# A change to a kernel

A Trainium2 kernel in raw Bass. Each change is traced through the code before it is run; then its result is given, and at the end why.

## The inputs

From the reference program:

~~~python
D_MODEL = 1024
BATCH = 1
SEQ = 512
DEPTH = 2
GRID_W = 64
CTX_LEN = 256
N_EVEN = (DEPTH + 1) // 2
N_ODD = DEPTH // 2
EPS = 1e-6
ROPE_THETA = 10000.0
CONV_K = 5
Q_BLOCK = 128
DN_HEADS = 8
DN_DK = 128
DN_DV = 128
DN_CHUNK = 64
SSD_HEADS = 16
SSD_HEAD_DIM = 64
SSD_GROUPS = 2
SSD_STATE = 128
SSD_CHUNK = 128
SSD_INNER = SSD_HEADS * SSD_HEAD_DIM
DA_HEADS = 8
DA_DIM = 64
MLA_HEADS = 8
MLA_Q_RANK = 512
MLA_KV_RANK = 256
MLA_NOPE = 128
MLA_ROPE = 64
MLA_V = 128
FFN_HIDDEN = ((8 * D_MODEL + 3 * 256 - 1) // (3 * 256)) * 256
DN_QK = DN_HEADS * DN_DK
DN_VW = DN_HEADS * DN_DV
SSD_BC = SSD_GROUPS * SSD_STATE
EV_CONV = 2 * DN_QK + DN_VW + SSD_INNER + 2 * SSD_BC
EV_GATE = DN_VW + SSD_INNER
EV_SMALL = 4 * DN_HEADS + 2 * SSD_HEADS
EV_IN = EV_CONV + EV_GATE + EV_SMALL
EV_CONV_SPLITS = [DN_QK, 2 * DN_QK, 2 * DN_QK + DN_VW, 2 * DN_QK + DN_VW + SSD_INNER, 2 * DN_QK + DN_VW + SSD_INNER + SSD_BC]
EV_MIX = DN_VW + SSD_INNER
DA_QK = DA_HEADS * 2 * DA_DIM
~~~

The reference program's inputs, by name, type and shape:

~~~text
x: float32 [1, 512, 1024]
c: float32 [1, 1024]
ctx: float32 [1, 256, 1024]
c_ctx: float32 [1024]
ada_w: float32 [2, 1024, 6144]
ada_b: float32 [2, 6144]
norm_mix: float32 [2, 1024]
norm_ffn: float32 [2, 1024]
ffn_w_in: float32 [2, 1024, 5632]
ffn_w_out: float32 [2, 2816, 1024]
ev_w_in: float32 [1, 1024, 6720]
ev_conv_w: float32 [1, 5, 4608]
ev_conv_b: float32 [1, 4608]
dn_a_log: float32 [1, 2, 8]
dn_dt_bias: float32 [1, 2, 8]
dn_norm: float32 [1, 128]
ssd_a_log: float32 [1, 2, 16]
ssd_dt_bias: float32 [1, 2, 16]
ssd_d: float32 [1, 16]
ssd_norm: float32 [1, 1024]
ev_w_out: float32 [1, 2048, 1024]
od_w_in: float32 [1, 1024, 3904]
da_q_norm: float32 [1, 64]
da_k_norm: float32 [1, 64]
da_lambda: float32 [1, 4, 64]
da_sub_norm: float32 [1, 128]
mla_q_a_norm: float32 [1, 512]
mla_w_uq: float32 [1, 512, 1536]
mla_kv_a_norm: float32 [1, 256]
mla_w_ukv: float32 [1, 256, 2048]
mla_q_norm: float32 [1, 192]
mla_k_norm: float32 [1, 192]
od_w_out: float32 [1, 2048, 1024]
~~~

## The kernel

This version passes the check below. Parts that the changes do not touch are left out, as marked.

~~~python
import math
from contextlib import ExitStack
import numpy as np
import concourse.bass as bass
from concourse import mybir
P = 128
D = 1024
KD = D // P
LAT = 512
CTX = 256
T = LAT + CTX
HALF = T // 2
# ... lines 13 to 69 left out
ADA_FIRST = 8
# ... lines 71 to 76 left out
def constants():
# ... lines 78 to 93 left out
    for r in range(P):
        axis = (r % 64) // 32
        pos = (t // GRID_W if axis == 0 else t % GRID_W).astype(np.float32)
        ang = pos * inv[r % 16]
        out[r, C_COS:C_COS + LAT] = np.cos(ang)
        out[r, C_SIN:C_SIN + LAT] = np.sin(ang) if r % 32 >= 16 else -np.sin(ang)
    return out
def schedule():
    table, slab, use, chunk = {}, 0, 0, 0
    stages = [("in0", 26, 1), ("out0", 8, 0)]
    for layer in (0, 1):
        if layer:
            stages += [("qk1", 8, 1), ("lat1", 4, 1), ("dv1", 4, 1), ("uq1", 6, 1), ("ukv1", 8, 1), ("out1", 8, 0)]
        for g, n in enumerate(GROUPS[layer]):
# ... lines 108 to 117 stand in the diff
INTRA = (4, 5, 0, 3, 1, 2)
SITEMS = ((0, 4), (0, 5), (1, 4), (1, 5), (0, 0), (0, 3), (0, 1), (0, 2), (1, 0), (1, 3), (1, 1), (1, 2))
SUNITS = {0: (0, 0), 1: (0, 1), 2: (1, 0), 3: (1, 1), 4: (0, 2), 6: (0, 3), 7: (0, 4), 8: (0, 5), 9: (1, 2), 10: (1, 3), 11: (1, 4),
          12: (1, 5)}
SFIN = {2: ((0, 4),), 3: ((0, 5),), 4: ((1, 4),), 5: ((1, 5),), 8: ((0, 1),), 9: ((0, 2),), 10: ((0, 0),), 11: ((0, 3),),
        12: ((1, 1), (1, 2)), 13: ((1, 3), (1, 0))}
HALVES = {1: ((0, LAT), (LAT, T)), 2: ((0, LAT), (LAT, T)), 3: ((0, CTX), (CTX, LAT))}
WHOLE = {1: 6, 2: 4, 3: 6}
SQUARED = {r: [(k, (0, 1)) for k in range(WHOLE[r])] + [(k, (x,)) for x in range(2) for k in range(WHOLE[r], KD)] for r in (1, 2, 3)}
SQUARED0 = {r: sum(len(SQUARED[x]) for x in range(1, r)) for r in (1, 2, 3)}
# ... lines 128 to 130 left out
NORM_OF = {1: (0, 3, V_NFFN), 2: (1, 0, V_NMIX + 8), 3: (1, 3, V_NFFN + 8)}
# ... lines 132 to 149 left out
def small_vectors(a):
    v = np.zeros((P, SMALL), np.float32)
    def put(col, src):
        src = np.asarray(src).reshape(-1, P)
        v[:, col:col + src.shape[0]] = src.T
# ... lines 155 to 168 left out
    for col, src in ((V_DAQ, a["da_q_norm"]), (V_DAK, a["da_k_norm"]),
                     (V_MQR, a["mla_q_norm"][:, P:P + 64]), (V_MKR, a["mla_k_norm"][:, P:P + 64])):
        put(col, np.concatenate([src.reshape(-1)] * 2))
        put(V_SWAP + (V_DAQ, V_DAK, V_MQR, V_MKR).index(col), np.concatenate([src.reshape(-1)] * 2)[np.arange(P) ^ 16])
    for k in range(CONV_K):
        put(V_TAP + P * (k // 3) + 36 * (k % 3), a["ev_conv_w"][0, k])
    v[0:64, V_LAM:V_LAM + 4] = a["da_lambda"][0].T
    v[:, 512:528] = a["dn_dt_bias"].reshape(1, 16)
    v[:, 528:560] = a["ssd_dt_bias"].reshape(1, 32)
    v[:, 560:576] = a["dn_a_log"].reshape(1, 16)
    v[:, 576:608] = a["ssd_a_log"].reshape(1, 32)
    for j in range(4):
        v[32 * j, 608] = v[32 * j + 1, 609] = 1.0
# ... lines 182 to 188 stand in the diff
    def by_row(w):
        return np.asarray(w).reshape(-1, P, w.shape[-1]).transpose(1, 0, 2)
    def cols(name, w, n, width):
        for s in range(n):
            put(S[name][0] + s, w[:, :, width * s:width * s + width])
    w0, w1 = by_row(a["ev_w_in"][0]), by_row(a["od_w_in"][0])
    cols("in0", w0, 26, 256)
    cols("out0", by_row(a["ev_w_out"][0]), 8, P)
    cols("out1", by_row(a["od_w_out"][0]), 8, P)
    for layer in range(2):
        fi, fo = by_row(a["ffn_w_in"][layer]).reshape(P, KD, 2, HIDDEN), by_row(a["ffn_w_out"][layer])
        for g, n in enumerate(GROUPS[layer]):
            c0 = sum(GROUPS[layer][:g])
            for s in range(n):
                put(S[f"fi{layer}{g}"][0] + s, fi[:, :, :, P * (c0 + s):P * (c0 + s + 1)])
            cols(f"fo{layer}{g}", fo[:, c0:c0 + n], 4, 256)
    cols("qk1", w1, 8, 256)
    cols("dv1", w1[:, :, 2048:3072], 4, 256)
    cols("lat1", w1[:, :, 3072:3840], 3, 256)
    put(S["lat1"][0] + 3, np.repeat(w1[:, :, None, 3840:3904], 2, axis=2))
# ... lines 209 to 216 stand in the diff
    gate[:, :, 0:64] = w0[:, :, EV_MAIN:EV_IN]
    return out, gate.reshape(P, KD * P)
def ada_blocks(w):
    l0 = np.asarray(w[0]).reshape(KD, P, 6 * D).transpose(1, 0, 2)
    out = np.empty((48, P, KD, 256), np.float32)
# ... lines 222 to 224 left out
    rows = np.asarray(w).transpose(0, 2, 1).reshape(48, 2, P, D).transpose(0, 2, 1, 3)
# ... lines 226 to 228 left out
def build(nc, a, out, scr):
# ... lines 230 to 232 left out
    S = schedule()
    whole = ExitStack()
    table = {}
    def sig(name):
        name = SHARED[name][0] if name in SHARED else name
        if name not in table:
            table[name] = whole.enter_context(nc.semaphore(name))
        return table[name]
# ... lines 241 to 244 left out
    with whole:
# ... lines 246 to 282 left out
        Wh = [tile(gemm, f"Wh{j}", [2048], f32r) for j in range(2)]
        Wl = [tile(gemm, f"Wl{j}", [2048], f32r) for j in range(2)]
# ... lines 285 to 368 left out
        def place(name, kb, shape, dt=f32):
            with ExitStack() as st:
                if kb:
                    tile(st, f"{name}_at", [int(256 * kb)])
                return tile(st, name, shape, dt)
# ... lines 374 to 390 left out
        G0h, G0l = place("G0h", 80, [4, T], f32r), place("G0l", 92, [4, T], f32r)
        Tb = [tuple(place(f"T{n}{j}", 104 + 12 * j + 6 * x, [4, HALF], f32r) for x, n in enumerate("hl")) for j in range(3)]
        sg, hd, adl = place("sg", 140, [T]), place("hd", 143, [T]), place("adl", 146, [2, D])
        first_sum, gate_sum, up_sum = place("first_sum", 154, [HALF])[:, :], gone[:, 0:HALF], gone[:, HALF:T]
        junk = place("junk", 140, [D])[:, :]
        weight_sums = {1: place("sum1", 30, [512])[:, :], 3: place("sum3", 14, [512])[:, :], 6: gone[:, T:T + 512]}
        spare = [place(f"spare{j}", kb, [2, HALF])[:, :, :] for j, kb in enumerate((86, 89, 98, 101))]
        sx = [xT[:, 4 * g:4 * g + 4, :] for g in range(2)]
        sflat = raws[:, :, :].rearrange("p a n -> p (a n)")
        gz = [place(f"gz{j}", 146.5 + 3 * j, [T]) for j in range(2)]
        sB, sC = ([sflat[:, 2048 * x + g * T:2048 * x + (g + 1) * T] for g in range(2)] for x in range(2))
        das, dak, mkh, mkl, mqh, mql, mrs = ([place(f"{n}{j}", at + (b0, b1)[j], shape, f32r) for j in range(2)] for n, at, b0, b1, shape in (
            ("das", 0, 64, 81, [2, LAT]), ("dak", 8, 64, 81, [2, T]), ("mkh", 0, 2, 95, [T]), ("mkl", 3, 2, 95, [T]),
            ("mqh", 0, 10, 101, [LAT]), ("mql", 2, 10, 101, [LAT]), ("mrs", 4, 10, 101, [LAT])))
        krh, krl = place("krh", 26, [T], f32r), place("krl", 29, [T], f32r)
        av, mv = [place("av0", 18, [T]), place("av1", 138, [T])], [place("mv0", 21, [T]), place("mv1", 78, [T])]
        uqh = [place(f"uqh{j}", 148 + 3 * j, [T], f32r) for j in range(2)]
        uql = place("uql", 116.5, [T], f32r)
        ones_r, blk_r = place("ones_r", 154, [P], f32r), place("blk_r", 154.5, [P], f32r)
        prb = [place(f"prb{j}", 120 + 6 * j, [2, T]) for j in range(3)]
        pT = [place(f"pT{j}", 109 + 2 * j, [4, P]) for j in range(4)]
        stats = place("stat", 146, [24])
        stat = [stats[:, 8 * j:8 * j + 8] for j in range(3)]
        def phase_begin(eng, k):
# ... lines 415 to 430 left out
        def wide(t, k=KD, w=256):
            return t[:, 0:k * w].rearrange("p (k n) -> p k n", k=k)
        def load_slab(sp, n, i):
            w = width(n, i)
            sp.wait_ge(sig("slab_lo"), 2 * i + n + 1)
            for x in range(2):
                h = slice(x * w // 2, (x + 1) * w // 2)
                src = a["slabs"][n + 2 * i, :, h] if type(i) is int else \
                    a["slabs"][ds(2 * i + n, 1), :, h].rearrange("a p n -> p (a n)")
                sp.dma_start(raw[n % 2][:, h], src).then_inc(sig(f"slab_in{n % 2}"), 16)
        def width(n, i):
# ... lines 442 to 449 stand in the diff
                        return 256 * m
            return 2048
        def hi_slab(act, n, i, before=None):
            w = width(n, i)
            act.wait_ge(sig(f"slab_in{n % 2}"), 32 * i + 32 * (n // 2 + 1))
            if before is not None:
                act.wait_ge(sig("gemm_done"), before)
            nc.scalar.activation(Wh[n % 2][:, 0:w], raw[n % 2][:, 0:w], ACT.Copy).then_inc(sig("slab_hi"), 1)
# ... lines 458 to 465 left out
        def product(pe, pair, use, lhs, rhs, k, w, m=P, order=None, ready=None, cols=None, done="gemm_done", span=None):
# ... lines 467 to 478 left out
            return last.then_inc(sig(done), 1) if done else last
# ... lines 480 to 483 left out
        def pe_wide(pe, name, k, hh, hl, w, ready=None, r=None):
            n0, ns, u0, c0 = S[name]
            def halves():
                slab_ready(pe, n0, 0)
                lw, ll = wide(Wh[n0 % 2], k), wide(Wl[n0 % 2], k)
                for x in range(2):
                    for cc in range(2):
# ... lines 491 to 496 left out
                        product(pe, cc, None if x else u0, lambda c: (lw[:, c, cc * P:(cc + 1) * P], ll[:, c, cc * P:(cc + 1) * P]),
                                lambda c, t0, t1: (hh[:, c, t0:t1], hl[:, c, t0:t1]), k, w, ready=arrived,
                                cols=((t0 // 512, t0 % 512, t0, t1),), done="gemm_done" if x else None)
            def body(i, last, slabs=(0, 1)):
                for jj in slabs:
# ... lines 502 to 504 left out
                    for cc in range(2):
                        lw, ll = wide(Wh[slot], k), wide(Wl[slot], k)
# ... lines 507 to 524 left out
        def pe_out(pe, name, r, tokens, w, order=None, arrived=None):
            n0, ns, u0, c0 = S[name]
            def chunk(k, j, **more):
                lw, ll = wide(Wh[(n0 + k) % 2], 16, P), wide(Wl[(n0 + k) % 2], 16, P)
# ... lines 529 to 542 left out
            for x in range(2):
                for k in (6, 7):
                    if x == 0:
                        slab_ready(pe, n0 + k, 0)
                    chunk(k, 6 + 2 * x + k - 6, use=None if x else u0 + k // 2,
                          cols=((x, 0) + HALVES[r][x],), done="gemm_done" if x else "lat_done")
# ... lines 549 to 553 left out
        def first_mixed(pe, k, s0, s1):
            n0, ns, u0, c0 = S["out0"]
            lw, ll = wide(Wh[(n0 + k) % 2], 16, P), wide(Wl[(n0 + k) % 2], 16, P)
# ... lines 557 to 563 left out
            product(pe, k, u0 if s0 == 0 else None, lambda c: (lw[:, c, :], ll[:, c, :]), mixed_tokens, 16, T,
                    ready=lambda s: pe.wait_ge(sig("mix_lo"), past("mix_lo") + s + 1), cols=BY_STREAM,
                    done="gemm_done" if s1 == 16 else None, span=(s0, s1))
        def pe_fo(pe, grp, first, n):
            n0, ns, u0, c0 = S[f"fo0{grp}"]
            def chunk(k, **more):
                slot, at = (n0 + k // 2) % 2, (k % 2) * P
                lw, ll = wide(Wh[slot], n), wide(Wl[slot], n)
# ... lines 572 to 574 left out
            for k in range(2):
                chunk(k, use=u0, span=(0, n - 1), done=None, ready=lambda s: pe.wait_ge(sig("hid_lo"), first + s + 1))
            for k in range(2):
                chunk(k, use=None, span=(n - 1, n), ready=lambda s: pe.wait_ge(sig("hid_lo"), first + s + 1))
# ... lines 579 to 582 left out
        def pe_fo_split(pe):
            n0, ns, u0, c0 = S["fo05"]
            first, n = sum(GROUPS[0][:5]), GROUPS[0][5]
            def chunk(k, j, **more):
                slot = (n0 + k // 2) % 2
                lw, ll = wide(Wh[slot], n), wide(Wl[slot], n)
# ... lines 589 to 593 left out
                at = (k % 2) * P
# ... lines 595 to 614 left out
        def pe_rows(pe, name, k, hh, hl):
            n0, ns, u0, c0 = S[name]
            def body(i, last):
                for jj in range(2):
# ... lines 619 to 621 left out
                    lw, ll = wide(Wh[slot], k), wide(Wl[slot], k)
                    for cc in range(2):
# ... lines 624 to 631 left out
                        ins.then_inc(sig("gemm_done"), 1)
# ... lines 633 to 656 left out
        def pe_setup(pe):
# ... lines 658 to 660 left out
            def step(c):
# ... lines 662 to 667 left out
                for cc, (h, l) in enumerate(((wide(Wh[0]), wide(Wl[0])), (wide(gWh, KD, P), wide(gWl, KD, P)))):
# ... lines 669 to 674 left out
                    if c == KD - 1:
                        ins.then_inc(sig("gates_done" if cc else "gemm_done"), 1)
# ... lines 677 to 690 left out
        def pe_in0(pe):
            n0, ns, u0, c0 = S["in0"]
            def chunk(i, n, cc):
                lw, ll = wide(Wh[n % 2]), wide(Wl[n % 2])
                product(pe, cc, 2 * i + u0 + n, lambda c: (lw[:, c, cc * P:(cc + 1) * P], ll[:, c, cc * P:(cc + 1) * P]),
                        lambda c, t0, t1: (Hh[:, c, t0:t1], Hl[:, c, t0:t1]), KD, T)
            def slab(i, n):
# ... lines 698 to 743 left out
        def z_taken(act, e):
# ... lines 745 to 749 left out
            if x:
                act.sem_inc(sig("gemm_done"), 1)
# ... lines 752 to 758 left out
        def z_store(sp, u):
            sp.wait_ge(sig("gz_out"), past("gz_out") + u + 1)
            sp.dma_start(scr["chunks"][48 + u], gz[u % 2][:, :]).then_inc(sig(f"store{u % 2}"), 16)
# ... lines 762 to 947 left out
        def unit(slot, d, last=NT - 1, first=0):
# ... lines 949 to 955 left out
        def scol(j, c, d, g, h0=0, n=8):
            at = 16 + 16 * d + 8 * g + h0
            return gcol[:, j, c, at:at + n]
        def pe_ssd(pe):
            def turned(n):
# ... lines 961 to 966 left out
                done = sum(len(x) for slot, x in SFIN.items() if slot + 1 < n - 2)
                if done:
                    pe.wait_ge(sig("ss_ln"), past("ss_ln") + done)
# ... lines 970 to 977 left out
            def exponents(n, f):
# ... lines 979 to 981 left out
                at = ps[:, 2 + f, :].rearrange("p (h n) -> p h n", h=4)
                early, late = slice(0, 64), slice(64, P)
# ... lines 984 to 1022 left out
            def spread(slot, d):
# ... lines 1024 to 1033 left out
                for j in range(4):
                    at = 16 * g + 8 * d + 2 * j
# ... lines 1036 to 1093 left out
        UNITS = []
        for first, n, w, span, gain, r in ((0, 8, LAT, 64, V_DAQ, 0), (8, 8, T, 64, V_DAK, 1), (36, 1, T, 64, V_MKR, 3),
                                           (16, 8, LAT, P, V_MQN, None), (24, 4, LAT, 64, V_MQR, 2), (28, 8, T, P, V_MKN, None)):
            for m in range(n):
                UNITS.append((first + m, w, span, gain, r, sum(x[4] is not None for x in UNITS)))
        QKV = []
        for name in ("qk1", "lat1", "dv1", "uq1", "ukv1"):
            for i in range(S[name][1]):
                for cc in range(1 if (name, i) == ("lat1", 3) else 2):
# ... lines 1103 to 1115 stand in the diff
            return halved(x[2]) if chunk_width(x) == T else pairbank(x[2], chunk_width(x))
        def latent(t, k):
            at = LAT * min(k, 4) + T * max(k - 4, 0)
            return t[:, at:at + (LAT if k < 4 else T)]
        def summed_by(eng, z):
            x = SQUARES[z]
            eng.wait_ge(sig("un_ss" if x[3] == "unit" else "la_ss"), x[4] + 1)
        def rooted_by(eng, z):
            x = ROOTS[z]
            eng.wait_ge(sig("un_root" if x[3] == "unit" else "la_root"), x[4] + 1 if x[3] == "unit" else x[4] // 2)
# ... lines 1126 to 1138 stand in the diff
                if s == 4:
                    pe_part_sum(pe, 2, 1)
            if (kind, m) == ("unit", 8):
                normed_low(pe, 2, 1, KD - 1)
            if kind != "rows":
                product(pe, cc, use, lambda c: (lw[:, c, cc * P:(cc + 1) * P], ll[:, c, cc * P:(cc + 1) * P]), tokens, k, chunk_width(x),
                        ready=arrived if chunk == S["qk1"][3] else None)
# ... lines 1146 to 1155 left out
            ins.then_inc(sig("gemm_done"), 1)
        ROUNDED = [x for x in SQUARES if x[3] == "latent" or 8 <= x[4] <= 16]
        def pe_sums(pe, x):
            name, n, cc, kind, m, use, chunk = x
# ... lines 1160 to 1181 left out
            ins.then_inc(sig("un_ss" if kind == "unit" else "la_ss"), 1)
# ... lines 1183 to 1194 left out
        ITEMS = []
        for hh in range(2):
# ... lines 1197 to 1204 left out
        def pe_attention(pe):
            def scores(i, n):
# ... lines 1207 to 1215 left out
                if kind == "da":
                    tq = slice(x * P, (x + 1) * P)
                    shared = 8 * i + sum(ITEMS[m % 12][0] == "da" for m in range(n))
                    for z, y in BESIDE:
# ... lines 1220 to 1222 left out
                        rows, q, k = slice(64 * b, 64 * b + 64), int(y == 2), int(y == 1)
# ... lines 1224 to 1276 left out
            for cc in range(2):
                pe.wait_ge(sig(f"gemm_evac{cc}"), S["out1"][2] + 1)
# ... lines 1279 to 1298 left out
        def quarter(n, q):
            half, rows = {0: (0, 0), 2: (0, 1), 4: (1, 0), 5: (1, 1)}[q]
# ... lines 1301 to 1313 left out
        def pe_seven(pe, grp):
            n0, ns, u0, c0 = S[f"fi0{grp}"]
            for s in range(ns):
                x = 4 * (grp - 1) + s
                for q, bank in enumerate(SEVEN):
# ... lines 1319 to 1333 left out
                    for k in range(4):
                        at = slice(P * k, P * k + P)
# ... lines 1336 to 1339 left out
                    ins.then_inc(sig("st_done" if q < 5 else "gemm_done"), 1)
# ... lines 1341 to 1417 left out
        def act_square(act, r, j):
            k, parts = SQUARED[r][j]
# ... lines 1420 to 1433 left out
        def act_part_high(act, r, x, k):
            layer, part, _ = NORM_OF[r]
# ... lines 1436 to 1464 left out
        def act_fo_split(act):
# ... lines 1466 to 1475 left out
            for j in range(4):
                act.wait_ge(sig("lat_evac"), SPLIT0[2] + j + 1)
                act_square(act, 2, 4 + j)
                if j == 0:
                    act.wait_ge(sig(f"slab_in{n0 % 2}"), 32 * ((n0 + 4) // 2 + 1))
                    nc.scalar.activation(Wh[n0 % 2][:, 1024:2048], raw[n0 % 2][:, 1024:2048], ACT.Copy).then_inc(sig("st_hi"), 1)
# ... lines 1482 to 1484 left out
            act.wait_ge(sig("gemm_done"), c0 + 6)
            nc.scalar.activation(Wh[n0 % 2][:, 0:1024], raw[n0 % 2][:, 0:1024], ACT.Copy).then_inc(sig("slab_hi"), 1)
# ... lines 1487 to 1490 left out
        def act_stage(act, name, evac, prefetch=True, begun=False):
            n0, ns, _, c0 = S[name]
# ... lines 1493 to 1502 left out
        def act_in0(act, gates):
            n0, ns, u0, c0 = S["in0"]
            def copy_out(i, jj, cc):
                act.wait_ge(sig("gemm_done"), 4 * i + c0 + 2 * jj + cc + 1)
# ... lines 1507 to 1549 left out
            def gate_body(i, last, taken=False):
                end = (IN0_SLABS - 1) % 2
                for jj in range(end + 1 if last else 2):
                    if not (last and jj == end) and not (taken and jj == 0):
                        hi_slab(act, n0 + 18 + jj + 1, i, before=4 * i + c0 + 36 + 2 * jj)
                    for cc in range(2):
# ... lines 1556 to 1559 left out
                        act.wait_ge(sig("gemm_done"), 4 * i + c0 + 36 + 2 * jj + cc + 1)
# ... lines 1561 to 1838 left out
        def act_late(act, name, i, jj):
            if name not in LATE:
                return
            u, per, half, _ = late_chunk(name, i, jj)
# ... lines 1843 to 1848 left out
        def act_piece(act, x, q):
# ... lines 1850 to 1857 left out
            elif s or q in (2, 3, 5, 6):
                act.wait_ge(sig("gemm_done"), c0 + 2 * s + q - 6 if s else c0 - 2 if q < 4 else c0)
            src = source(n, q)
            nc.scalar.activation(by_k(piece(Wh, q)), src, ACT.Copy).then_inc(sig("st_hi" if q < 6 else "slab_hi"), 1)
# ... lines 1862 to 1890 left out
        def act_ffn(act, layer, w):
            gh = Gh if layer else G0h
            for grp, n in enumerate(GROUPS[layer]):
                name = f"fi{layer}{grp}"
                def hidden(i, jj, u0):
                    gate, prod = (sgb[jj], hdb[jj]) if layer else (sg, hd)
                    act.wait_ge(sig("gemm_done"), 4 * i + S[name][3] + 2 * jj + 1)
# ... lines 1898 to 1911 left out
                    else:
# ... lines 1913 to 1915 left out
                        act.wait_ge(sig("gemm_done"), S["fo00"][3])
# ... lines 1917 to 2056 left out
        def act_qkv1(act):
            def taken(x):
                name, n, cc, kind, m, use, chunk = x
                w = chunk_width(x)
                act.wait_ge(sig("gemm_done"), chunk + 1)
# ... lines 2062 to 2079 left out
            def rooted(x):
                if x not in ROOTS:
                    return
                name, n, cc, kind, m, use, chunk = x
                y, w = ROOTS.index(x), chunk_width(x)
                unit = kind == "unit"
                act.wait_ge(sig("un_ss" if unit else "la_ss"), m + 1)
                if y >= 2:
                    v = ROOTS[y - 2]
                    act.wait_ge(sig("un_done" if v[3] == "unit" else "la_n"), v[4] + 1)
                rs = urs[y % 2][:, 0:w]
                nc.scalar.activation(rs, banks(6, 2, w), ACT.Ln, scale=1.0 / (UNITS[m][2] if unit else 512 if m == 3 else 256),
                                     bias=epsc[:, 0:1]).then_inc(sig("un_root" if unit else "la_root"), 1)
                rooted_by(act, y)
                nc.scalar.activation(rs, rs, ACT.Exp, scale=-0.5).then_inc(sig("un_rec" if unit else "la_rec"), 1)
            def unit_high(x):
                if x[3] != "unit":
                    return
                m, e, w = x[4], STORED.index(x), chunk_width(x)
                act.wait_ge(sig("un_done"), m + 1)
                high_free(act, m)
                nc.scalar.activation(uh[m % 2][:, 0:w], ebuf[e % 4][:, 0:w], ACT.Copy, scale=DA_SCALE if m < 8 else 1.0)\
                    .then_inc(sig("un_hi"), 1)
            def latent_high(k):
                act.wait_ge(sig("la_n"), k + 1)
# ... lines 2105 to 2111 stand in the diff
                    rooted(QKV[q - 1])
                if q == 1:
                    act_root(act, 2, 1)
                if q > 1:
                    unit_high(QKV[q - 2])
# ... lines 2117 to 2119 left out
                if (kind, m) == ("unit", 16):
# ... lines 2121 to 2129 left out
        def pool_stage(pool, name, prefetch=True, first=0):
            n0, ns, _, c0 = S[name]
# ... lines 2132 to 2232 left out
        def pool_ssd(pool):
            def mask(n, x):
# ... lines 2235 to 2238 left out
                at = 8 * g + 4 * f
# ... lines 2240 to 2255 left out
            def scaled(slot, d):
# ... lines 2257 to 2263 left out
                at = 16 * d + 8 * g
                nc.gpsimd.tensor_tensor(sxs[g][d][:, :].rearrange("p (h n) -> p h n", h=8),
                                        xtok[:, g, c, :].rearrange("p (h n) -> p h n", h=8),
                                        dte[:, c, at:at + 8].unsqueeze(2).broadcast_to([P, 8, 64]), ALU.mult).then_inc(sig("ss_x"), 1)
            def gated(x):
                g, c = x
                reads, items = y_touch(c, g)
                pool.wait_ge(sig("ss_acc"), past("ss_acc") + reads)
                pool.wait_ge(sig("sd_yi"), past("sd_yi") + items)
# ... lines 2273 to 2309 left out
        def pool_ffn0(pool):
# ... lines 2311 to 2323 left out
            for c0, done, name in ((1024, past("st_hi") + 121, "st"), (0, n + 1, "slab")):
                cols = slice(c0, c0 + 1024)
                pool.wait_ge(sig(f"{name}_hi"), done)
# ... lines 2327 to 2390 left out
        def dve_gains(dve, r):
            layer, part, gain = NORM_OF[r]
# ... lines 2393 to 2396 left out
        def dve_part_steps(dve, r, x):
            layer, part, _ = NORM_OF[r]
# ... lines 2399 to 2438 left out
        def dve_late(dve, name, i, jj):
# ... lines 2440 to 2442 left out
            done = 2 + 2 * ADA_IN0 - ADA_FIRST
            two = 2 if name in BOTH else 1
            dve.wait_ge(sig("mod_evac"), call + done)
# ... lines 2446 to 2454 left out
            at = slice(0, 2) if per == 2 else slice(jj, jj + 1)
# ... lines 2456 to 2539 left out
        def dve_deltanet(dve, g):
# ... lines 2541 to 2572 left out
            for j in range(BS - 1):
# ... lines 2574 to 2576 left out
                for d, (rows, pivot, cols) in enumerate(spans):
                    if j:
                        dve.wait_ge(sig("dn_sv"), sv + 4 * j + 7 + d)
                    nc.vector.tensor_tensor(held[d], Bs[d][:, rows, pivot].broadcast_to([P, n, j + 1]),
                                            V[d][:, pivot, cols].broadcast_to([P, n, j + 1]), ALU.mult).then_inc(sig("dn_sv"), 1)
                for d, (rows, pivot, cols) in enumerate(spans):
                    dve.wait_ge(sig("dn_sv"), sv + 4 * j + 9 + d)
                    nc.vector.tensor_tensor(V[d][:, rows, cols], V[d][:, rows, cols], held[d], ALU.subtract).then_inc(sig("dn_sv"), 1)
# ... lines 2585 to 2678 left out
        def dve_ssd(dve):
# ... lines 2680 to 2747 left out
            def slab_low(n):
                dve.wait_ge(sig("slab_hi"), n + 1)
                nc.vector.tensor_tensor(Wl[n % 2][:, :], raw[n % 2][:, :], Wh[n % 2][:, :].bitcast(f32), ALU.subtract).then_inc(sig("slab_lo"), 1)
            def mixed_low(c):
                dve.wait_ge(sig("mix_hi"), past("mix_hi") + c + 1)
                if c < 8:
                    lat, ctx, ll, lc = mst[c % 4][:, 0:LAT], mst[c % 4][:, LAT:T], MlL[:, c, :], MlC[:, c, :]
                else:
                    g = c // 4 - 2
                    dve.wait_ge(sig("ss_out"), past("ss_out") + max(n + 1 for n, x in enumerate(FINS) if x[0] == g))
                    lat, ctx, ll, lc = (t[g][:, c % 4, w] for t in (sz, szl) for w in (slice(0, LAT), slice(LAT, T)))
# ... lines 2759 to 2806 left out
        def residual(dve, use, pair, layer, part, k, w, cols=None):
            dve.wait_ge(sig("gemm_done"), use)
# ... lines 2809 to 2814 left out
        def residual_half(dve, r, x, k, pair, layer, part, done):
            t0, t1 = HALVES[r][x]
            c = 48 * layer + 8 * part + k
            if x:
                dve.wait_ge(sig("gemm_done"), done)
# ... lines 2820 to 2823 left out
        def dve_added(dve, r, k, x=None):
            parts = (0, 1) if x is None else (x,)
# ... lines 2826 to 2913 left out
        def dve_seven(dve, grp):
            n0, ns, u0, c0 = S[f"fi0{grp}"]
            for s in range(ns):
# ... lines 2917 to 2936 left out
                nc.vector.tensor_tensor(first_sum, first_sum, ps[:, 0, 0:HALF], ALU.add).then_inc(sig("gemm_evac0"), 1)
                dve.wait_ge(sig("gemm_done"), c0 + 2 * s + 1)
# ... lines 2939 to 2942 left out
                dve.wait_ge(sig("gemm_done"), c0 + 2 * s + 2)
# ... lines 2944 to 2949 left out
        def dve_ffn(dve, layer, w):
            gh, gl = (Gh, Gl) if layer else (G0h, G0l)
            for grp, n in enumerate(GROUPS[layer]):
                first = 22 * layer + sum(GROUPS[layer][:grp])
                n0, ns, u0, c0 = S[f"fi{layer}{grp}"]
                def hidden(i):
                    for jj in range(2):
# ... lines 2957 to 2959 left out
                        dve.wait_ge(sig("gemm_done"), 4 * i + c0 + 2 * jj + 2)
# ... lines 2961 to 3001 left out
        def dve_qkv1(dve):
            def square_low(x):
                name, n, cc, kind, m, use, chunk = x
# ... lines 3005 to 3011 left out
            def squared(x):
                name, n, cc, kind, m, use, chunk = x
# ... lines 3014 to 3018 left out
            def unit(x):
                m, y, e = x[4], ROOTS.index(x), STORED.index(x)
                _, w, span, gain, r, rv = UNITS[m]
# ... lines 3022 to 3068 left out
            def ended(x):
                if x[3] == "unit":
                    unit(x)
                elif x in ROOTS:
                    latent_normed(x)
# ... lines 3074 to 3080 stand in the diff
                if x in ROUNDED:
                    square_low(x)
                if kind == "unit" and m > 16:
                    squared(x)
                if q:
                    ended(QKV[q - 1])
                if q > 1:
                    unit_low(QKV[q - 2])
# ... lines 3089 to 3104 left out
        def dve_attention(dve):
            def maxima(i, n):
# ... lines 3107 to 3114 left out
                done = 4 * (n // 12) + sum(ITEMS[m][0] == "ml" for m in range(n % 12)) + 1
                dve.wait_ge(sig("at_x"), past("at_x") + 4 * i + done)
                nc.vector.tensor_scalar(st[:, 0:2], st[:, 0:2], -192 ** -0.5, None, ALU.mult).then_inc(sig("at_m"), 1)
            def weights(i, n):
# ... lines 3119 to 3128 left out
                done = sum(ITEMS[m % 12][0] == "da" for m in range(n % 12)) + 8 * (n // 12) + 1
                dve.wait_ge(sig("at_w"), past("at_w") + i * 8 + done)
# ... lines 3131 to 3141 left out
            dve.sem_inc(sig("gemm_evac0"), 1)
# ... lines 3143 to 3201 left out
        def sp_stage(sp, name, start=0):
            n0, ns, _, c0 = S[name]
# ... lines 3204 to 3223 left out
        def sync_program(sp):
# ... lines 3225 to 3256 left out
            for g in range(2):
# ... lines 3258 to 3271 left out
                if g:
                    sp.wait_ge(sig("gz_raw"), past("gz_raw") + 8)
                    for x in range(2):
                        sp.dma_start(sx[x], scr_p[:, 4 * x + 24:4 * x + 28, :]).then_inc(sig(f"sd_in{x}"), 16)
                        for t, m in ((sB[x], 32 + x), (sC[x], 34 + x)):
                            sp.dma_start(t, scr["chunks"][m]).then_inc(sig(f"sd_in{x}"), 16)
# ... lines 3278 to 3298 left out
                sp.wait_ge(sig("ss_out"), past("ss_out") + max(n + 1 for n, x in enumerate(FINS) if x[0] == g))
                sp.dma_start(xT[:, 4 * g:4 * g + 4, :], a["xT"][4 * g:4 * g + 4].rearrange("k p t -> p k t")).then_inc(sig(f"x_back{g}"), 16)
            sp_stage(sp, "out0", 1)
            sp_ffn(sp, 0)
            for s in range(2):
# ... lines 3304 to 3318 stand in the diff
                    stored(sp, unit_store(8))
                    heads_da_keys(sp, 0, 0)
# ... lines 3321 to 3346 stand in the diff
                sp.wait_ge(sig(f"ustore{j}"), 16 * sum(x[3] == "rows" for x in STORED[j::4]))
            for j in range(2):
                sp.wait_ge(sig(f"uh{j}"), past(f"uh{j}") + 32 * len(range(j, len(UNITS), 2)))
            heads_da_keys(sp, 0, 1)
            heads_da_queries(sp, 0, 1)
            heads_ml_rope(sp, 0, 1)
            heads_ml_queries(sp, 0, 1)
            heads_ml_keys(sp, 0, 1)
            for x in range(2):
                head_values(sp, 0, 1, x)
# ... lines 3357 to 3377 left out
        def stored(sp, e):
            m = STORED[e][4]
            if STORED[e][3] == "unit":
                sp.wait_ge(sig(f"uh{m % 2}"), past(f"uh{m % 2}") + 32 * (m // 2 + 1))
            else:
                sp.wait_ge(sig(f"ustore{e % 4}"), 16 * rows_stored(e))
        def heads_da_keys(sp, i, hh):
            for part, name in enumerate(("chunks", "lows")):
                sp.dma_start(dak[hh][:, part, :].bitcast(f32), scr[name][2 * i + hh + 8, :, :]).then_inc(sig(f"da_in{hh}"), 16)
        def heads_da_queries(sp, i, hh):
            for part, name in enumerate(("chunks", "lows")):
                sp.dma_start(das[hh][:, part, :].bitcast(f32), scr[name][2 * i + hh, :, 0:LAT]).then_inc(sig(f"da_in{hh}"), 16)
        def rope_keys(sp):
            for part, name in enumerate(("chunks", "lows")):
                for half in range(2):
                    sp.dma_start((krh, krl)[part][64 * half:64 * half + 64, :].bitcast(f32), scr[name][36, 0:64, :]).then_inc(sig("kr_in"), 16)
        def heads_ml_rope(sp, i, hh):
            for half, name in enumerate(("chunks", "lows")):
                sp.dma_start(mrs[hh][64 * half:64 * half + 64, :].bitcast(f32), scr[name][24 + i, 64 * hh:64 * hh + 64, 0:LAT])\
                    .then_inc(sig(f"ml_in{hh}"), 16)
        def heads_ml_queries(sp, i, hh):
            for part, name in enumerate(("chunks", "lows")):
                sp.dma_start((mqh, mql)[part][hh][:, :].bitcast(f32), scr[name][2 * i + hh + 16, :, 0:LAT]).then_inc(sig(f"ml_in{hh}"), 16)
        def heads_ml_keys(sp, i, hh):
            for part, name in enumerate(("chunks", "lows")):
                sp.dma_start((mkh, mkl)[part][hh][:, :].bitcast(f32), scr[name][2 * i + hh + 28, :, :]).then_inc(sig(f"ml_in{hh}"), 16)
        def head_values(sp, i, hh, x):
            sp.dma_start((av, mv)[x][hh][:, :].rearrange("p (t n) -> p t n", n=P),
                         vscr[x].rearrange("(t p) n -> p t n", p=P)[:, :, ds(256 * i + P * hh, P)]).then_inc(sig(f"at_in{hh}{x}"), 16)
        def store_chunk(sp, x):
            name, n, cc, kind, m, use, chunk = x
            e = STORED.index(x)
            if kind == "rows":
                sp.wait_ge(sig(f"gemm_evac{cc}"), use + 2)
                src = ebuf[e % 4][:, :].rearrange("p (t n) -> p t n", t=3)
                dst = vscr[int(name == "ukv1")].rearrange("(t p) n -> p t n", p=P)[:, 3 * cc:3 * cc + 3, 256 * (m // 2):256 * (m // 2) + 256]
            else:
                first, w = UNITS[m][0:2]
                for name, t, dst in (("un_hi", uh, "chunks"), ("un_lo", ul, "lows")):
                    sp.wait_ge(sig(name), past(name) + m + 1)
                    sp.dma_start(scr[dst][first, :, 0:w], t[m % 2][:, 0:w].bitcast(f32)).then_inc(sig(f"uh{m % 2}"), 16)
                return
            sp.dma_start(dst, src).then_inc(sig(f"ustore{e % 4}"), 16)
        block = whole.enter_context(nc.Block())
        @block.sync
        def _(sp):
            sync_program(sp)
        @block.scalar
        def _(act):
            scalar_program(act)
        @block.gpsimd
        def _(pool):
            gpsimd_program(pool)
        @block.vector
        def _(dve):
            vector_program(dve)
        @block.tensor
        def _(pe):
            tensor_program(pe)
def kernel(**inputs):
# ... lines 3438 to 3453 left out
    scr = {"chunks": nc.dram_tensor("chunks", (52, P, T), f32, **kw).ap(),
           "values": nc.dram_tensor("values", (2, T, D), f32, **kw).ap(),
           "lows": nc.dram_tensor("lows", (37, P, T), f32, **kw).ap(),
           "mix": nc.dram_tensor("mix", (16, P, T), f32, **kw).ap()}
# ... lines 3458 to 3460 left out
~~~

## The check

Each version is built for the chip and then run in the instruction-level simulator with its race detector on. The run must end, and the outputs must be finite and agree with the reference within bounds. A version can fail by a data race, a semaphore race, a deadlock, NaN or inf, wrong values, a read of memory that it has not written, or a refusal by the build. The simulator fills memory that was never written with NaN and refuses most reads of bytes that still belong to an earlier tile. The race detector takes semaphore waits and drains, with what follows from them, as order. Queue order serves between TensorE's matmuls and transposes, except in the row-tile case below; on another engine it does not order a compute instruction's write after an earlier compute instruction's read, whatever the distance. It also counts as data races, when nothing orders them, two engines on one PSUM bank and 32-partition quadrant, reads included; two matmuls from different row tiles of one tiling mode into one bank and quadrant; and two Pool instructions in which different Q7 cores both read or both write the same 16 partitions, the cores being counted from each operand's start partition. A wait on an engine's compute instruction covers its earlier compute instructions. Most reads of SBUF or PSUM bytes last written under another tensor's name are refused, padding included.

## Change 1, to the kernel above

~~~diff
--- before.py
+++ after.py
@@ -108,10 +108,11 @@
             stages += [(f"fi{layer}{g}", n, 1), (f"fo{layer}{g}", 4, 1)]
     for name, n, wide in stages:
         table[name] = (slab, n, use, chunk)
-        slab += n
+        slab += KV_SLABS if name == "ukv1" else n
         chunk += (2 * n if wide else n) - (name == "lat1")
         use += n if wide else n // 2
     return table
+KV_SLABS = 2
 GROUPS = ((2, 4, 4, 4, 4, 4), (8, 8, 6))
 ATT_ORDER = (8, 9, 10, 0, 11, 1, 12, 2, 13, 3, 14, 4, 15, 5, 6, 7)
 ORDER = ((4, 5, 0, 1, 2, 3), (5, 4, 3, 2, 1, 0))
@@ -182,7 +183,7 @@
     return v
 def slabs(a):
     S = schedule()
-    out = np.zeros((sum(n for name, (_, n, _, _) in S.items()), P, 2048), np.float32)
+    out = np.zeros((sum(KV_SLABS if name == "ukv1" else n for name, (_, n, _, _) in S.items()), P, 2048), np.float32)
     def put(n, w):
         w = np.ascontiguousarray(w).reshape(P, -1)
         out[n, :, 0:w.shape[1]] = w
@@ -209,8 +210,9 @@
     wq, wkv = by_row(a["mla_w_uq"][0]).reshape(P, 4, 8, 192), by_row(a["mla_w_ukv"][0]).reshape(P, 2, 8, 256)
     for s in range(4):
         put(S["uq1"][0] + s, wq[:, :, 2 * s:2 * s + 2, 0:P])
-        put(S["ukv1"][0] + 2 * s, wkv[:, :, 2 * s:2 * s + 2, 0:P])
-        put(S["ukv1"][0] + 2 * s + 1, wkv[:, :, 2 * s:2 * s + 2, P:256])
+    for s in range(KV_SLABS):
+        put(S["ukv1"][0] + s, np.concatenate([wkv[:, :, 2 * h:2 * h + 2, P * v:P * v + P].reshape(P, 512)
+                                              for h in (2 * s, 2 * s + 1) for v in range(2)], axis=1))
     for s in range(2):
         put(S["uq1"][0] + 4 + s, wq[:, :, 4 * s:4 * s + 4, P:192])
     gate = np.zeros((P, KD, P), np.float32)
@@ -442,8 +444,6 @@
             n = n + 2 * i if type(i) is int else n
             if n == S["lat1"][0] + 3 or S["uq1"][0] <= n < S["ukv1"][0]:
                 return 1024
-            if S["ukv1"][0] <= n < S["out1"][0]:
-                return 512
             for l in (0, 1):
                 for g, m in enumerate(GROUPS[l]):
                     if S[f"fo{l}{g}"][0] <= n < S[f"fo{l}{g}"][0] + 4:
@@ -1103,13 +1103,16 @@
                     up = name == "ukv1"
                     m = i // 2 * 2 + cc if up else 2 * i + cc
                     kind = "rows" if name == "dv1" or up and i % 2 else "latent" if name == "lat1" and m < 6 else "unit"
-                    QKV.append((name, S[name][0] + i, cc, kind, m if kind != "unit" else sum(x[3] == "unit" for x in QKV),
+                    QKV.append((name, S[name][0] + (i // 4 if up else i), cc, kind, m if kind != "unit" else sum(x[3] == "unit" for x in QKV),
                                 S[name][2] + i, S[name][3] + 2 * i + cc))
         SQUARES = [x for x in QKV if x[3] != "rows"]
         STORED = [x for x in QKV if x[3] != "latent"]
         ROOTS = [x for x in QKV if x[3] == "unit" or x[3] == "latent" and x[4] in (3, 5)]
         def chunk_width(x):
             return UNITS[x[4]][1] if x[3] == "unit" else T if x[3] == "rows" or x[4] >= 4 else LAT
+        def begins_slab(x):
+            q = QKV.index(x)
+            return not q or QKV[q - 1][1] != x[1]
         def placed(t):
             return in_halves(t) if t.shape[-1] == T else t
         def taken_from(x):
@@ -1126,13 +1129,14 @@
         def pe_chunk(pe, x):
             name, n, cc, kind, m, use, chunk = x
             k, cols = {"uq1": 4, "ukv1": 2}.get(name, KD), P if (kind, m) == ("unit", 16) else 256
-            lw, ll = wide(Wh[n % 2], k, cols), wide(Wl[n % 2], k, cols)
+            at = 512 * ((chunk - S[name][3]) // 2 % 4) if name == "ukv1" else 0
+            lw, ll = wide(Wh[n % 2][:, at:], k, cols), wide(Wl[n % 2][:, at:], k, cols)
             def tokens(c, t0, t1):
                 if k == KD:
                     return Hh[:, c, t0:t1], Hl[:, c, t0:t1]
                 c = c if k == 4 else c + 4
                 return latent(Lh, c)[:, t0:t1], latent(Ll, c)[:, t0:t1]
-            if cc == 0:
+            if begins_slab(x):
                 slab_ready(pe, n, 0)
             def arrived(s):
                 normed_low(pe, 2, 0, s)
@@ -2105,7 +2109,7 @@
                 nc.scalar.activation(latent(Lh, k), latent(Lr, k), ACT.Copy).then_inc(sig("la_hi"), 1)
             for q, x in enumerate(QKV):
                 name, n, cc, kind, m, use, chunk = x
-                if cc == 0 and n + 1 < S["out1"][0]:
+                if begins_slab(x) and n + 1 < S["out1"][0]:
                     hi_slab(act, n + 1, 0, before=chunk)
                 taken(x)
                 if q:
@@ -3074,7 +3078,7 @@
             scaled, low = dve_part_steps(dve, 2, 1)
             for q, x in enumerate(QKV):
                 name, n, cc, kind, m, use, chunk = x
-                if cc == 0 and n + 1 < S["out1"][0]:
+                if begins_slab(x) and n + 1 < S["out1"][0]:
                     if q == 0:
                         dve.wait_ge(sig("slab_lo"), n + 3)
                     dve_lo_slab(dve, n + 1, 0)
@@ -3304,15 +3308,10 @@
                 load_slab(sp, S["qk1"][0] + s, 0)
             sp.wait_ge(sig("gemm_done"), S["qk1"][3])
             n0 = S["qk1"][0]
-            for n in range(n0, S["out1"][0] + 1):
-                early = "rows" if n >= S["ukv1"][0] + 6 else None
+            for n in range(n0, S["ukv1"][0]):
+                load_slab(sp, n + 2, 0)
                 for x in STORED:
-                    if (x[1], x[3]) == (n - 1, early):
-                        store_chunk(sp, x)
-                if n < S["out1"][0]:
-                    load_slab(sp, n + 2, 0)
-                for x in STORED:
-                    if x[1] == n - 1 and x[3] != early:
+                    if x[1] == n - 1:
                         store_chunk(sp, x)
                 if n == S["uq1"][0] + 1:
                     sp.wait_ge(sig("gemm_done"), S["uq1"][3])
@@ -3321,26 +3320,36 @@
                 if n == S["uq1"][0] + 2:
                     stored(sp, unit_store(0))
                     heads_da_queries(sp, 0, 0)
-                if n == S["ukv1"][0] + 1:
+            rounds = [[x for x in STORED if x[1] == S["ukv1"][0] - 1]] + \
+                [[x for x in STORED if x[0] == "ukv1" and (x[6] - S["ukv1"][3]) // 2 == i] for i in range(S["ukv1"][1])]
+            for i, done in enumerate(rounds):
+                for x in done:
+                    if i >= 6 and x[3] == "rows":
+                        store_chunk(sp, x)
+                if 6 <= i < 8:
+                    load_slab(sp, S["out1"][0] + i - 6, 0)
+                for x in done:
+                    if i < 6 or x[3] != "rows":
+                        store_chunk(sp, x)
+                if i == 1:
                     sp.wait_ge(sig("gemm_done"), S["ukv1"][3])
                     for e in (unit_store(16), unit_store(25)):
                         stored(sp, e)
                     rope_keys(sp)
-                if n == S["ukv1"][0] + 2:
+                if i == 2:
                     stored(sp, unit_store(17))
                     heads_ml_rope(sp, 0, 0)
                     heads_ml_queries(sp, 0, 0)
-                if n == S["ukv1"][0] + 3:
+                if i == 3:
                     stored(sp, unit_store(29))
                     heads_ml_keys(sp, 0, 0)
                     for x in STORED:
-                        if x[1] == S["dv1"][0]:
+                        if x[0] == "dv1":
                             stored(sp, STORED.index(x))
                     head_values(sp, 0, 0, 0)
-                if n == S["ukv1"][0] + 4:
-                    for x in STORED:
-                        if x[1] == S["ukv1"][0] + 1:
-                            stored(sp, STORED.index(x))
+                if i == 4:
+                    for x in rounds[2]:
+                        stored(sp, STORED.index(x))
                     head_values(sp, 0, 0, 1)
             phase_begin(sp, 12)
             for j in range(4):
~~~

### Trace

1. Hunks in order.
 - `schedule`: `slab += KV_SLABS if name == "ukv1" else n`, with `KV_SLABS = 2`. The `use` and `chunk` advances are untouched, and the entry still holds n = 8.
 - `slabs`: output rows are counted to match, and ukv1 is packed as two 2048-column slabs of four 512-column blocks.
 - `width`: the 512 case for ukv1 is gone.
 - `QKV`: the slab field becomes `S[name][0] + i // 4` for ukv1. `begins_slab` is new.
 - `pe_chunk`: offset `at` into Wh/Wl; `slab_ready` moves from `cc == 0` to `begins_slab`.
 - ACT and DVE: conversion of the next slab also moves to `begins_slab`.
 - SP: the loop stops at ukv1's first slab, then nine `rounds` run the stores, head loads and two out1 loads.

2. Numbering. Let K = S["ukv1"][0]. Formerly out1 began at K+8; now it begins at K+2. Both have K's parity, so the slots `n % 2` of out1 and all later slabs are unchanged. Slab numbers stay contiguous, so `32 * (n // 2 + 1)` on `slab_in{n % 2}` still counts one 32-step per slab of that parity. `slab_hi` and `slab_lo` still advance once per slab. The array `out` has `KV_SLABS` rows for ukv1, which agrees with the numbering. `KV_SLABS` is a module name, read only when the functions run.

3. Do the weights land where PE reads them? `wkv[:, :, 2*h:2*h+2, P*v:P*v+P]` is [128, 2, 2, 128], reshaped to 512 columns with k outermost. The concatenation on axis 1 orders (h, v) as (2s,0), (2s,1), (2s+1,0), (2s+1,1). The old slab index was i = 2h + v. PE takes `at = 512 * ((chunk - S[name][3]) // 2 % 4)`, and chunk − base = 2i + cc.
 - i = 0: at 0, slab K, h = 0, v = 0.
 - i = 3: at 1536, slab K, h = 1, v = 1.
 - i = 5: at 512, slab K+1, h = 2, v = 1.
 - i = 7: at 1536, slab K+1, h = 3, v = 1.
 All match. `wide(..., 2, 256)` takes 512 columns from there, so the last ends at 2048 exactly. Slicing an access pattern again is what `latent(Lh, c)[:, t0:t1]` already does. For other names `at` is 0. The byte offset is a multiple of 2048, so element alignment holds.

4. Width. For n = K or K+1 the lat1/uq1 test fails, no `fo` range contains n, and 2048 is returned. `load_slab` moves two halves of 1024, and `hi_slab` copies 2048. Every column was written by the DMA, as four blocks fill the row. `dve_lo_slab`'s body is left out; its call is unchanged in form and it already serves 2048-wide qk1 slabs.

5. Is `begins_slab` equal to `cc == 0` elsewhere? QKV is built by name, i, cc. Each earlier stage has its own slab per i, so the slab field changes exactly at cc 0, including after lat1's last slab with its single chunk. In ukv1 it is true at i = 0 and i = 4 with cc 0. At q = 0 the `not q` term gives true, so DVE's `slab_lo` wait there remains.

6. Is Wh overwritten while PE reads it? At ukv1 i = 0, ACT does `hi_slab(act, K + 1, 0, before=chunk)`: gemm_done at ukv1's first chunk number means all uq1 products have finished, and slot (K+1)%2 held slab K−1, uq1's last. DVE's low half follows that `slab_hi`. At i = 4, K+2 is not below out1, so nothing is converted, as the old code ended. PE's `slab_ready(pe, K+1, 0)` comes at i = 4; chunks i = 5, 6, 7 follow in PE's own stream and read the same converted slab. Slab K stays until out1's first slab is converted. The lines for that conversion are left out. Slot K%2 formerly had its last reader at round 6 and now at round 3, and slot (K+1)%2 still has its last reader in round 7, so any gemm_done wait that sufficed still does.

7. Could SP stall ACT? SP at n = K−2 loads K, and at n = K−1 loads K+1, waiting `slab_lo` for K−1. DVE converts K−1 at the start of slab K−2, so no later work is needed. ACT wants K+1 at ukv1 round 0. The order load, then stores of n−1 is the old one in this range, because `early` was None there. For n up to K−1 the sequence is therefore identical. In the rounds SP has fewer `slab_lo` waits than before, so these add no new cycle.

8. Out1 loads. At i = 6 and 7 `load_slab(sp, out1 + i - 6, 0)` gives K+2 and K+3, the two loads the old n = K+6 and K+7 issued. K+2 waits `slab_lo` ≥ K+3. The q = 0 wait `n + 3` for slab n shows that low half n leaves `slab_lo` at n + 3, so K+3 is slab K's low half; raw's readers, the high copy and the low subtraction, are both finished. K+3 waits likewise for K+1. The earlier DMA increments on the same `slab_in` were observed by ACT before that, so they do not mix.

9. Rounds. `rounds[0]` holds slab K−1's chunks and `rounds[i]` ukv1 step i−1; nine entries stand for old n = K..K+8. Rows at i ≥ 6 still go before the load. The last trip, i = 8, stores step 7 with no load, as before. With the slab field now shared by four steps, selection by `x[6]` keeps steps apart: (chunk − base)//2 = 1 gives exactly both cc of step 1 in `rounds[2]`. At i = 4 those two have been issued in i = 2, so `stored` can be met.

10. `x[0] == "dv1"` now waits for all dv1 rows rather than the first slab's. Can this hang or race? All of them were issued in the first loop, before i = 3. Head 0 needs columns 0:128, covered by the first slab, so the wait is wider than necessary. Could `ustore{e % 4}` mix increments with step 1's row stores, issued at i = 2? `store_chunk` waits `gemm_evac{cc}`, and the evacuation refills the same `ebuf[e % 4]`. The wait guarding that refill is in left-out lines, unchanged by the diff. The old code already made such waits at the same place, with later stores behind them.

11. Did the removed loads carry order that head loads need? Old loads at K..K+5 held SP for `slab_lo` and thereby for DVE and gemm_done. The loads into krh/krl are under `gemm_done >= S["ukv1"][3]`, still at i = 1. Old n = K+1 waited slab K+1's low half, done by DVE at step 0's start. Now i = 1 stores step 0's units, waiting `un_hi` and `un_lo`, which come after those chunks. At i = 2, for mrs/mqh/mql, the old wait reached DVE's start of step 1; the unit lows of step 0 are made with `unit_low(QKV[q - 2])`, which DVE issues inside step 1 or later. At i = 3, step 2's unit lows are waited for, later than the old start of step 2. So the stores impose at least that order. The removed `slab_lo` waits leave no uncovered destination.

12. Left-out parts of `taken`, the PE rows product and `pe_sums` unpack n, but use cc, m, use and chunk in the printed places; the unseen uses cannot be judged. The riskiest new access is PE's read of Wh/Wl at `at` through steps 5 to 7 without another `slab_ready`; it closes on the `before=chunk` wait and the missing conversion at i = 4. No printed line shows a fault, so the forecast is a pass.

Verdict before the run: it passes the check (chance of passing: 90 in 100).

### Result

The version failed with a data race.

~~~text
RaceCondition: Single-core race (core 0)
READ(Wh1) without proper synchronization with prior op WRITE(mqh0) that updates mix_hi to 64, but this READ only waited on mix_hi >= 16. The prior op is SDMA packets on HWDGE queue of SP (qSPDynamicHW) engines 0,1,2,3,4,5,6,7,8,9,10,11,12,13,14,15 (#373 on engine 0).
Prior Instruction I-989 :  SP DMACopy out=[dt.float32@mqh0_set:[[512, 128], [1, 512]]] in=[dt.float32@chunks_set+1572864:[[768, 128], [1, 512]]] queue=qSPDynamicHW mode=Copy oob_is_err=True cce_op=AluOpType.bypass single_packet=False ant_dge_precooked=True  update:S[mix_hi]+=16
Current Instruction I-21578 :  PE Matmult wait:S[gemm_evac0]>=104 out=[dt.float32@ps_set:[[4096, 128], [1, 256]]] in=[dt.float32r@Wh1_set+512:[[2048, 128], [1, 256]], dt.float32r@Lh_set+2048:[[3584, 128], [1, 128]]] start_tensor_calc=True stop_tensor_calc=False tile_size=(128, 128) tile_position=(0, 0) 
~~~

## Trying a fix

The message: PE reads Wh1 from column 512 while SP's DMA wrote mqh0 over those bytes. S["ukv1"][0] is 102, so slab 103 is in Wh1 and `at` = 512 is step 5. SP issues `heads_ml_queries(sp, 0, 0)` at `i == 2`. Removing `return 512` from `width` set this off: mqh0 starts at 10 KiB, and the placements 2, 5, 10, 12, 14, 18, 21, 26 and 29 likely are the parts past column 512 of Wh0, Wh1, Wl0 and Wl1. Thus krh, krl, mrs0, mqh0 and mql0 must follow step 7, and mkh0, mkl0, av0 and mv0 must follow step 3, each by a `gemm_done` wait. Delaying the loads keeps two full slabs; moving tiles needs space that no printed line shows. The keys load stays last, keeping `ml_in0`'s order.

~~~diff
--- before.py
+++ after.py
@@ -3336,20 +3336,22 @@
                     for e in (unit_store(16), unit_store(25)):
                         stored(sp, e)
-                    rope_keys(sp)
                 if i == 2:
                     stored(sp, unit_store(17))
-                    heads_ml_rope(sp, 0, 0)
-                    heads_ml_queries(sp, 0, 0)
                 if i == 3:
                     stored(sp, unit_store(29))
-                    heads_ml_keys(sp, 0, 0)
                     for x in STORED:
                         if x[0] == "dv1":
                             stored(sp, STORED.index(x))
-                    head_values(sp, 0, 0, 0)
                 if i == 4:
                     for x in rounds[2]:
                         stored(sp, STORED.index(x))
-                    head_values(sp, 0, 0, 1)
+                    sp.wait_ge(sig("gemm_done"), S["ukv1"][3] + 8)
+                    for x in range(2):
+                        head_values(sp, 0, 0, x)
+            sp.wait_ge(sig("gemm_done"), S["out1"][3])
+            rope_keys(sp)
+            heads_ml_rope(sp, 0, 0)
+            heads_ml_queries(sp, 0, 0)
+            heads_ml_keys(sp, 0, 0)
             phase_begin(sp, 12)
             for j in range(4):
~~~

Step 3 ends at chunk base + 8 and step 7 at S["out1"][3], so every load into a weight tail follows that slab's last PE read. All stores are issued before the final wait, so it should close no cycle. Each `stored` wait keeps its place and `ml_in0` its order. The risk left is an unseen tile in raw's tails, now filled to 2048 columns, or a left-out count tied to eight slabs. A pass is likelier than not. Chance of passing: 79 in 100.

The patched version passed the check.

The run confirms that with these loads after the two `gemm_done` waits no race is left; the patched version was not run on a chip. It cures the fault, keeps both full slabs, and gives up overlapping the rope, query and key loads with the late rounds; the value loads may still overlap them. The tile layout rests on left-out lines. By it "must follow step 7" holds for `krl` and `mrs0`: `mqh0` needs step 5, `krh` and `mql0` step 6. "must follow step 3" holds for `mkl0` and `mv0`; `mkh0` and `av0` need step 2. These four needed no new `gemm_done` wait, however. At `i == 3` `store_chunk` first waits for `un_hi` of step 2's second unit, and ACT raises that in `unit_high(QKV[q - 2])` only after `taken(x)` has waited for `gemm_done` at `S["ukv1"][3] + 8`, the end of step 3. So the wait added at `i == 4` repeats an order that already held, and holding the `mkh0` and `mkl0` loads until step 7 is more order than the fault asks for. Smaller slabs with moved buffers are another place to mend. No run tested either wait alone.

## Why change 1 failed

The check's own rule decides: a compute instruction's access must be ordered, by waits or drains and what follows from them, after the conflicting DMA's completion or before its issue. The Trainium skill's DMA page likewise gives a kernel author the completion semaphore as the order. Before the change, the narrow width kept ukv1 off the bytes of the head buffers. A chip is harmed: once the DMA lands, step 5 multiplies by query data, and a wait by PE on that DMA could not restore the weights (not run).

The trace in hindsight. Step 4 went wrong. It closed the new width on "Every column was written by the DMA, as four blocks fill the row" and never asked what else occupied columns 512 to 2047 of Wh and Wl. Step 6 was wrong too: it said "Slab K stays until out1's first slab is converted", counting only slab conversions as writers of Wh and Wl, while the head loads also write there. For slab K those loads come after its last read; slab K+1 is the one they overwrite too early. Step 11 then concluded "The removed `slab_lo` waits leave no uncovered destination" without comparing one destination address, and step 12 named the right read, PE at `at`, but considered only later slab conversions as its overwriter.

The printed placements fill 6 KiB runs with a 2 KiB hole before each. Four such 8 KiB periods match four 2048-column weight tiles, and the removed `return 512` is 2 KiB of f32. Together they pointed to the old width as what kept the head loads off live weights. Other pairs, such as `krh` on `Wl1` in steps 5 and 6, likely clashed too; the patched version delays those loads as well. `mkl0` shares bytes with `Wh0` of steps 2 and 3, but its load already came after step 3, so that pair shares bytes without a race.

To carry over. When a change widens what is live in a tile that hand-placed buffers share, compare the byte ranges and lifetimes of every buffer placed over that tile. A deleted width limit may be the only thing that kept them apart.
